# A change to a kernel

A Trainium2 kernel in raw Bass. Each change is traced through the code before it is run; then its result is given, and at the end why.

## The inputs

From the reference program:

~~~python
D_MODEL = 2048
BATCH = 1
SEQ = 256
DEPTH = 1
MLA_HEADS = 8
QK_NOPE = 128
QK_ROPE = 64
V_HEAD = 128
Q_LORA = 512
KV_LORA = 512
ROPE_THETA = 10000.0
Q_BLOCK = 128
GDN_HEADS = 8
GDN_DK = 128
GDN_DV = 128
CONV_WIDTH = 4
CHUNK = 64
GDN_QK = GDN_HEADS * GDN_DK
GDN_V = GDN_HEADS * GDN_DV
CONV_CH = 2 * GDN_QK + GDN_V
D_FF = ((8 * D_MODEL // 3 + 255) // 256) * 256
EPS = 1e-6
IN_SIZES = (Q_LORA, KV_LORA, QK_ROPE, GDN_QK, GDN_QK, GDN_V, GDN_V, GDN_HEADS, GDN_HEADS, 2 * D_MODEL)
IN_WIDTH = Q_LORA + KV_LORA + QK_ROPE + 2 * GDN_QK + 2 * GDN_V + 2 * GDN_HEADS + 2 * D_MODEL
GRID_W = 64
MIX_WIDTH = D_MODEL
CONV_WIDTH_2 = MIX_WIDTH // 2
NA_HEADS = 16
NA_HEAD_DIM = (MIX_WIDTH - CONV_WIDTH_2) // NA_HEADS
NA_WIDTH = NA_HEADS * NA_HEAD_DIM
CONV_KERNEL = 31
WIN_ROWS_MAX = 8
WIN_COLS = 16
D_FF_2 = 4 * D_MODEL
IN_COLS = 2 * CONV_WIDTH_2 + 3 * NA_WIDTH
RMS_EPS = 1e-6
LN_EPS = 1e-5
NEG_INF = -1e30
_drawn_inputs = setup_inputs
def setup_inputs(seed=0):
    out = dict(first_inputs(seed))
    for name, value in second_inputs(seed + 1).items():
        if name != "x":
            out[name + "_2"] = value
    return out
def setup_inputs(seed=0):
    import zlib
    import numpy as np
    out = dict(_drawn_inputs(seed))
    spreads = {}
    factors = {'b_ada': 4.874,
     'norm_mix': 8.0,
     'norm_ffn': 8.0,
     'q_a_norm': 8.0,
     'kv_a_norm': 8.0,
     'gdn_norm': 8.0,
     'b_dw_2': 4.215,
     'conv_ln_b_2': 7.949,
     'rpb_2': 8.0}
    for name, (base, spread) in spreads.items():
        noise = np.random.default_rng([zlib.crc32(name.encode()), seed]).standard_normal(out[name].shape)
        drawn = base * np.exp(spread * noise) if base else spread * noise
        out[name] = jnp.asarray(drawn.astype(out[name].dtype))
    for name, factor in factors.items():
        out[name] = (out[name] * factor).astype(out[name].dtype)
    return out
~~~

## The kernel

This version passes the check below. Parts that the changes do not touch are left out, as marked.

~~~python
import numpy as np
import concourse.bass as bass
from concourse import mybir
from contextlib import ExitStack
T = 256
NRAW, NEARLY, NHL = 5, 8, 3
LAG, EVLAG, AHEAD = 3, 4, 2
N_TILES = 6848
N_ADA = 192
LATE = [(2, 0), (2, 1), (3, 1), (4, 1), (3, 0), (4, 0), (5, 0), (5, 1)]
WOUT_ORDER = [8, 9, 10, 11, 12, 0, 1, 2, 3, 4, 5, 6, 7, 13, 14, 15]
APART = 5
GROUPS = 4
ROWS_AHEAD = 1
# ... lines 15 to 20 stand in the diff
for _name, _w in (("c", 16), ("b_ada", 96), ("norm_mix", 16), ("norm_ffn", 16), ("q_a_norm", 4), ("kv_a_norm", 4),
                  ("conv_w", 96), ("gdn_norm", 1), ("final_norm", 16), ("pre_mix", 16), ("post_mix", 16),
                  ("pre_mlp", 16), ("post_mlp", 16), ("w_dw", 248), ("b_dw", 8), ("ln_g", 8), ("ln_b", 8),
                  ("A_log", 8), ("dt_bias", 8), ("eps", 2)):
    COLS[_name] = (_n, _w)
# ... lines 26 to 29 left out
for _name, _w in (("ones", 128), ("tri", 128), ("ident", 128), ("rot", 128), ("invf", 1), ("ch", 128),
# ... lines 31 to 64 left out
    def wait_ge(self, *signals):
        for s in signals:
            if s is None:
                continue
            if isinstance(s, list):
                self.wait_ge(*s)
            elif s[1] > self.passed.get(s[0], 0):
                self.e.wait_ge(self.sem[s[0]], s[1])
                self.passed[s[0]] = s[1]
class Walk:
# ... lines 75 to 80 left out
    def do(self, step, sem, *a, n=1, **k):
        at = self.count.get(sem, 0)
        self.count[sem] = at + n
        if step in self.mine:
            self.mine[step](*a, **(dict(k, at=at) if n > 1 else k))
        return (sem, at + n)
    def load(self, step, sem, *a, **k):
        at = self.count.get(sem, 0)
# ... lines 89 to 94 left out
    def later(self, gen, lag=0, gap=LAG):
        self.pending.append([self.tile + lag, gen, gap])
# ... lines 97 to 114 left out
    def need(self, lst, i):
        while lst[i] is None:
            self.force()
        return lst[i]
# ... lines 119 to 122 left out
    def __init__(self, walk, items, free=None):
        self.walk, self.items = walk, items
        self.free = [free for _ in items]
        self.idle = list(range(len(items)))
    def get(self):
        while not self.idle:
            self.walk.force()
        i = self.idle.pop(0)
        return i, self.items[i], self.free[i]
    def release(self, i, *signals):
        self.free[i] = list(signals)
        assert i not in self.idle
        self.idle.append(i)
def run(gen):
    for _ in gen:
# ... lines 138 to 160 left out
def program(nc, xT, pos, cols_d, consts_d, wada, wst, bias_d, gain_d, out, log):
# ... lines 162 to 167 left out
    add, sub, mult = ALU.add, ALU.subtract, ALU.mult
    ctx = ExitStack()
    with ctx:
# ... lines 171 to 177 left out
        H2 = sb("H2", [128, 16, 512], f32r)
# ... lines 179 to 184 left out
        TV = sb("TV", [128, 4, 256])
        TE = sb("TE", [128, 3, 256])
        RS = sb("RS", [128, 3, 256])
        SQ = sb("SQ", [128, 2, 256])
        ADA = sb("ADA", [128, 1024])
        X = sb("X", [128, 16, 256])
        B1 = sb("B1", [128, 24, 256])
        B2 = sb("B2", [128, 24, 256])
        B3 = sb("B3", [128, 8, 256])
        BANK = [ctx.enter_context(nc.psum_tensor(f"BK{i}", [128, 512], f32)) for i in range(8)]
        S = {n: ctx.enter_context(nc.semaphore("s_" + n)) for n in SIGNALS + LOADS}
        def raw_at(slot):
            return RAW[:, slot, :] if slot < NRAW else EARLY[:, slot - NRAW, :]
        def col(name, j=0, w=1):
            return CO[:, COLS[name][0] + j:COLS[name][0] + j + w]
        def cn(name, a=0, b=None):
            o, w = CONSTS[name]
            return CN[:, o + a:o + (w if b is None else b)]
# ... lines 203 to 208 left out
        def m28(x):
            return x.rearrange("p (m h) -> p m h", m=2)
# ... lines 211 to 217 left out
        KPE, COS, SIN, F, Q = (B3[:, i, :] for i in (0, 2, 3, 4, 5))
        KPES = (B3[:, 0, :], B3[:, 1, :])
        BA, GS = B3[:, 4, :], B3[:, 5, :]
        def gs(o, w=16):
            return GS[:, o:o + w]
        BA_T, BETA, SPX, SPE, GG, GC, GL, BG, DK = (gs(0, 32), gs(32), gs(48), gs(64), gs(80), gs(96), gs(112), gs(128), gs(144))
        EA = GS[:, 160:168]
        KBG, KDEC, VB, AT, LT, CT, MM_, MT = (pair(X, 2 * i) for i in range(8))
        SS, DD, EG, QG, UU = pair(B2, 16), pair(B2, 18), pair(B2, 20), pair(B2, 22), pair(B3, 6)
        SM = SC[:, 64:256]
        FP = SC[:, 48:64]
        RQ, RV = SC[:, 0:2], SC[:, 2:4]
# ... lines 230 to 235 stand in the diff
        BB = [B2[:, 13 + i, :] for i in range(4)]
        MEAN = B2[:, 17, :]
        Y = [B2[:, i, :] for i in range(16)]
        Z = [B1[:, i, :] for i in (8, 9, 10, 11, 16, 17, 18, 19)]
        YA = [B2[:, i, :] for i in range(16)]
        YT = B2[:, 0:16, :].rearrange("p a t -> p (a t)").rearrange("p (m n) -> p m n", m=2)
        GAIN = B1[:, 0:8, :].rearrange("p a t -> p (a t)")
        SQT = [pair(B1, 8 + 2 * i) for i in range(8)]
# ... lines 244 to 252 left out
        def sync(e):
# ... lines 254 to 256 left out
            def load_consts(a, b, free):
                q.wait_ge(free)
                e.dma_start(CN[:, a:b], consts_d[:, a:b]).then_inc(S["consts"], 16)
            def load_x(i):
                e.dma_start(X[:, 4 * i:4 * i + 4, :], xT[:, 4 * i:4 * i + 4, :]).then_inc(S[f"x{i}"], 16)
            def load_x2(i, free):
                q.wait_ge(free)
                e.dma_start(X[:, 4 * i:4 * i + 4, :], xT[:, 4 * i:4 * i + 4, :]).then_inc(S["xr"], 16)
# ... lines 265 to 284 left out
        def tensor(e):
# ... lines 286 to 300 left out
            def tile_tokens(u, i, bks, H, k, first, last, lo, h, free, at):
# ... lines 302 to 309 left out
            def x_turn(bk, m, g, ready, free):
# ... lines 311 to 314 left out
            def direct(slot, i, bk, o, k, last, raw, h, free):
# ... lines 316 to 318 left out
            def c_spread(bk, i, c, consts, free):
                q.wait_ge(c, consts, free)
                for n in range(4):
                    r = e.matmul(bk[:, 128 * n:128 * n + 128], SC[:, 4 * i + n:4 * i + n + 1].broadcast_to([128, 128]), cn("ident"), start=True, stop=True)
                r.then_inc(S["pre_p"], 1)
# ... lines 324 to 329 stand in the diff
                if tail:
                    q.wait_ge(tail)
                    r = e.matmul(bk[:, 0:256], cn("ones"), SQ[:, 1, :], start=False, stop=True)
                r.then_inc(S["st_p"], 1)
            def spin(bk, n, free):
                q.wait_ge(free)
                for i in range(n):
                    r = e.matmul(bk[:, 0:256], cn("ones"), CN[:, 0:256], start=True, stop=True)
                r.then_inc(S["spin"], 1)
            def acc2_sum(bk, squares, free):
                q.wait_ge(squares, free)
                e.matmul(bk[:, 0:256], cn("ones"), ACC2, start=True, stop=True).then_inc(S["st_p"], 1)
            def rope_turn(bk, src, ready, free):
                q.wait_ge(ready, free)
                e.matmul(bk[:, 0:256], cn("rot"), src, start=True, stop=True).then_inc(S["ev_p"], 1)
            def kpe_swap(bk, ready, free):
                q.wait_ge(ready, free)
                e.matmul(bk[:, 0:256], cn("ident", -64, 64), KPE, start=True, stop=True).then_inc(S["ev_p"], 1)
            def ba_turn(bk, ready, free):
# ... lines 349 to 352 left out
            def cumulate(bk, gates, free):
                q.wait_ge(gates, free)
                e.matmul(bk[:, 0:16], cn("tri"), GG, start=True, stop=True)
                e.matmul(bk[:, 16:32], cn("ch"), GG, start=True, stop=True).then_inc(S["l2_p"], 1)
            def row_sum(bk, n, t, first, last, square, free):
                q.wait_ge(square, free)
                e.matmul(bk[:, 0:256], cn("slide", 7 - n, 135 - n), t, start=first, stop=last).then_inc(S["l2_p"], 1)
# ... lines 360 to 409 left out
            def mla_scores(bk, qb, o, qn, kn, qp, qt, kt, pt, kpe, free):
                q.wait_ge(qt, kt, pt, kpe, free)
# ... lines 412 to 433 left out
            def conv_sum(bk, ready, free):
                q.wait_ge(ready, free)
                for j in range(8):
                    r = e.matmul(bk[:, 0:256], cn("ones"), CA[j], start=(j == 0), stop=(j == 7))
                r.then_inc(S["cv_p"], 1)
            def conv_square_sum(bk, a, square, free):
                q.wait_ge(square, free)
# ... lines 441 to 447 stand in the diff
                      conv_sum=conv_sum, conv_square_sum=conv_square_sum))
        def scalar(e):
            q = Engine(e, S)
            def c_sigmoid(cols):
                q.wait_ge(cols)
                e.activation(SC[:, 16:32], col("c", 0, 16), ACT.Sigmoid).then_inc(S["pre_a"], 1)
            def half_row(i, src, ready, free):
                q.wait_ge(ready, free)
                e.activation(ADA[:, 512 * i:512 * i + 512], src, ACT.Copy).then_inc(S["mod_a"], 1)
            def modulated(j, mod, x):
                q.wait_ge(mod, x)
                e.activation(HF[j], X[:, j, :], ACT.Identity, bias=MOD[:, j:j + 1], scale=SC[:, 32 + j:33 + j]).then_inc(S["ev_a"], 1)
            def hi(u, slot, raw, used):
                q.wait_ge(raw, used)
                e.activation(HI[:, u % NHL, :], raw_at(slot), ACT.Copy).then_inc(S["hi"], 1)
            def copy_sum(dst, src, done, free):
                q.wait_ge(done, free)
                e.activation(dst, src, ACT.Copy).then_inc(S["ev_a"], 1)
            def split_hi(hi, src, bias, scale, ready, free):
                q.wait_ge(ready, free)
                if bias is not None:
                    e.activation(hi, src, ACT.Identity, bias=bias).then_inc(S["ev_a"], 1)
                else:
                    e.activation(hi, src, ACT.Copy, scale=1.0 if scale is None else scale).then_inc(S["ev_a"], 1)
            def tanh(dst, src, scale, ready, free=None):
                q.wait_ge(ready, free)
                e.activation(dst, src, ACT.Tanh, scale=scale).then_inc(S["ev_a"], 1)
            def sigmoid(dst, src, ready, free):
                q.wait_ge(ready, free)
                e.activation(dst, src, ACT.Sigmoid).then_inc(S["ev_a"], 1)
# ... lines 478 to 483 stand in the diff
            def gained(dst, src, scale, ready):
                q.wait_ge(ready)
                e.activation(dst, src, ACT.Copy, scale=scale).then_inc(S["ev_a"], 1)
            def root_table():
                e.preload_act_table_set("natural_log_exp_and_others")
            def root_guess(y, src, scale, eps, ready, at):
                q.wait_ge(ready)
                e.activation(y, src, ACT.Ln, scale=scale, bias=CO[0:y.shape[0], eps:eps + 1]).then_inc(S["st_a"], 1)
                q.wait_ge(("st_a", at + 1))
                e.activation(y, y, ACT.Exp, scale=-0.5).then_inc(S["st_a"], 1)
# ... lines 494 to 509 stand in the diff
                e.activation(BG, GC, ACT.Exp).then_inc(S["l2_a"], 1)
            def row_square(t, src, ready, free):
                q.wait_ge(ready, free)
                e.activation(t, src, ACT.Square).then_inc(S["l2_a"], 1)
            def soft_exp(p, c, ready):
                q.wait_ge(ready)
                e.activation(p, p, ACT.Exp, bias=SM[:, c:c + 1], accum_out=SM[:, c + 1:c + 2]).then_inc(S["at_a"], 1)
            def padded(dst, bk, done, free, at):
                q.wait_ge(done, free)
                e.activation(dst[0:64, 0, :], bk[0:64, 0:256], ACT.Copy).then_inc(S["at_a"], 1)
                e.activation(dst[64:128, 1, :], bk[64:128, 0:256], ACT.Copy).then_inc(S["at_a"], 1)
            def soft_scale(p, c, share):
                q.wait_ge(share)
                e.activation(p, p, ACT.Copy, scale=SM[:, c + 2:c + 3]).then_inc(S["at_a"], 1)
            def tap_first(dst, src, o, ready, weights):
                q.wait_ge(ready, weights)
                e.activation(dst, src, ACT.Copy, scale=CO[:, o + 3:o + 4]).then_inc(S["ev_a"], 1)
            def conv_first(j, ready, free, weights):
                q.wait_ge(ready, free, weights)
                o = COLS["w_dw"][0] + 31 * j
                e.activation(CA[j], UP[:, j, 0:256], ACT.Identity, bias=col("b_dw", j), scale=CO[:, o:o + 1]).then_inc(S["cv_a"], 1)
            def turned_rows(dst, src, scale, done, free):
                q.wait_ge(done, free)
# ... lines 533 to 535 left out
            def turned(dst, src, done, free):
                q.wait_ge(done, free)
                e.activation(dst, src, ACT.Copy).then_inc(S["at_a"], 1)
            def g_exp(dst, src, ready, free=None):
                q.wait_ge(ready, free)
                e.activation(dst, src, ACT.Exp).then_inc(S["gd_a"], 1)
            def g_copy(dst, src, done, free):
                q.wait_ge(done, free)
                e.activation(dst, src, ACT.Copy).then_inc(S["gd_a"], 1)
            def conv_square(a, ready):
                q.wait_ge(ready)
                e.activation(B1[:, a:a + 4, :], B1[:, 9 + a:13 + a, :], ACT.Square).then_inc(S["cv_a"], 1)
            def conv_affine(t, j, ready, free):
                q.wait_ge(ready, free)
                e.activation(t, CA[j], ACT.Identity, scale=col("ln_g", j), bias=col("ln_b", j)).then_inc(S["cv_a"], 1)
            def conv_tanh(y, t, ready, free):
# ... lines 552 to 558 stand in the diff
            def c_silu(ready, cols):
                q.wait_ge(ready, cols)
                e.tensor_tensor(SC[:, 0:16], SC[:, 16:32], col("c", 0, 16), mult).then_inc(S["pre_v"], 1)
            def halve(name, n, cols):
                q.wait_ge(cols)
                e.tensor_scalar(col(name, 0, n), col(name, 0, n), 0.5, None, mult).then_inc(S["pre_v"], 1)
            def norm_product(cols):
                q.wait_ge(cols)
                e.tensor_tensor(FP, col("final_norm", 0, 16), col("pre_mix", 0, 16), mult).then_inc(S["pre_v"], 1)
# ... lines 568 to 570 left out
            def unit_dot(slot, row, dst, start, raw, ready):
                q.wait_ge(raw, ready)
                e.tensor_tensor_reduce(raw_at(slot), raw_at(slot), row, 1.0, start, mult, add, dst).then_inc(S["ada"], 1)
            def x_scaled(j, norm, x):
                q.wait_ge(norm, x)
                e.tensor_tensor(X[:, j, :], X[:, j, :], RS[:, 0, :], mult).then_inc(S["ad_v"], 1)
            def mod_row(j, sums, cols):
                q.wait_ge(sums, cols)
                e.scalar_tensor_tensor(SC[:, 32 + j:33 + j], MOD[:, 16 + j:17 + j], 1.0, col("norm_mix", j), add, mult).then_inc(S["mod_v"], 1)
            def lo(u, slot, hi, used):
                q.wait_ge(hi, used)
                e.tensor_tensor(LO[:, u % NHL, :], raw_at(slot), HI[:, u % NHL, :].bitcast(f32), sub).then_inc(S["lo"], 1)
            def sum_halves(dst, bk, t, copied, free):
                q.wait_ge(copied, free)
                e.tensor_tensor(dst, bk[:, 0:256], t, add).then_inc(S["ev_v"], 1)
            def angle(pos_in, consts, at):
                q.wait_ge(pos_in, consts)
# ... lines 588 to 608 left out
                    e.scalar_tensor_tensor(lo, src, bias, hi.bitcast(f32), add, sub).then_inc(S["ev_v"], 1)
                elif scale is not None:
                    e.scalar_tensor_tensor(lo, src, scale, hi.bitcast(f32), mult, sub).then_inc(S["ev_v"], 1)
                else:
                    e.tensor_tensor(lo, src, hi.bitcast(f32), sub).then_inc(S["ev_v"], 1)
            def tensors(dst, a, b, op, ready, free=None):
                q.wait_ge(ready, free)
                e.tensor_tensor(dst, a, b, op).then_inc(S["ev_v"], 1)
            def scaled(dst, a, scalar, b, op0, op1, ready, free=None):
                q.wait_ge(ready, free)
                e.scalar_tensor_tensor(dst, a, scalar, b, op0, op1).then_inc(S["ev_v"], 1)
            def root_half(t, src, scale, eps, logged):
                q.wait_ge(logged)
                e.tensor_scalar(t, src, -0.5 * scale, -0.5 * eps, mult, add).then_inc(S["st_v"], 1)
            def root_out(y, t, half, guess, at):
                q.wait_ge(half, guess)
                e.tensor_tensor(t, t, y, mult).then_inc(S["st_v"], 1)
                q.wait_ge(("st_v", at + 1))
                e.tensor_tensor(t, t, y, mult).then_inc(S["st_v"], 1)
                q.wait_ge(("st_v", at + 2))
                e.scalar_tensor_tensor(y, t, 1.5, y, add, mult).then_inc(S["st_v"], 1)
            def total(ready):
                q.wait_ge(ready)
                e.tensor_reduce(VT, SUMT.rearrange("p (m g) -> p m g", m=2), AX, add).then_inc(S["st_v"], 1)
            def stat_product(dst, a, b, ready):
                q.wait_ge(ready)
                e.tensor_tensor(dst, a, b, mult).then_inc(S["st_v"], 1)
            def gain(scale, normname, a, b, mod, cols, free):
                q.wait_ge(mod, cols, free)
                e.scalar_tensor_tensor(SC[:, 32 + a:32 + b], MOD[:, 16 * scale + a:16 * scale + b], 1.0, col(normname, a, b - a), add, mult).then_inc(S["ad_v"], 1)
            def normed(t, j, gained, norm, x, free):
                q.wait_ge(gained, norm, x, free)
                e.scalar_tensor_tensor(t, X[:, j, :], SC[:, 32 + j:33 + j], RS[:, 0, :], mult, mult).then_inc(S["ad_v"], 1)
# ... lines 642 to 646 left out
                e.tensor_tensor(dst, src, COS, mult).then_inc(S["ev_v"], 1)
            def rope_sin(dst, t, bk, turned, cos, free, at):
                q.wait_ge(turned, cos, free)
                e.tensor_tensor(t, bk[:, 0:256], SIN, mult).then_inc(S["ev_v"], 1)
                q.wait_ge(("ev_v", at + 1))
                e.tensor_tensor(dst, dst, t, add).then_inc(S["ev_v"], 1)
            def taps(dst, t, o, first, at):
                q.wait_ge(first)
                for s in (1, 2, 3):
                    q.wait_ge(("ev_v", at + s - 1) if s > 1 else None)
                    e.scalar_tensor_tensor(dst[:, s:256], t[:, 0:256 - s], CO[:, o + 3 - s:o + 4 - s], dst[:, s:256], mult, add).then_inc(S["ev_v"], 1)
# ... lines 658 to 668 stand in the diff
                q.wait_ge(("l2_v", at + 1))
                e.scalar_tensor_tensor(m28(GG), m28(SPX), -1.0, EA.unsqueeze(1).broadcast_to([128, 2, 8]), mult, mult).then_inc(S["l2_v"], 1)
            def cumulated(bk, summed, at):
                q.wait_ge(summed)
                e.tensor_copy(GC, bk[:, 0:16]).then_inc(S["l2_v"], 1)
# ... lines 674 to 679 stand in the diff
            def unit_rows(bk, j, i, scale, spread):
                q.wait_ge(spread)
                e.scalar_tensor_tensor(B1[:, j, :], B1[:, j, :], scale, bk[:, 256 * i:256 * i + 256], mult, mult).then_inc(S["l2_v"], 1)
            def mla_mask(p, ps, qb, scores, free):
                q.wait_ge(scores, free)
                e.scalar_tensor_tensor(p, ps, 192.0 ** -0.5, cn("mm", 128 - 128 * qb, 256), mult, add).then_inc(S["at_v"], 1)
            def na_mask(p, ps, i, scores, bias, free):
                q.wait_ge(scores, bias, free)
                e.scalar_tensor_tensor(p, ps, RQ[:, i % 2:i % 2 + 1], BB[i % 4], mult, add).then_inc(S["at_v"], 1)
# ... lines 689 to 692 left out
            def query_zero(free):
                q.wait_ge(free)
                e.memset(B2[:, 18:22, :], 0.0).then_inc(S["at_v"], 1)
# ... lines 696 to 701 left out
            def soft_share(c, grown):
                q.wait_ge(grown)
                e.reciprocal(SM[:, c + 2:c + 3], SM[:, c + 1:c + 2]).then_inc(S["at_v"], 1)
# ... lines 705 to 729 left out
            def g_less(dst, bk, done, more=None):
                q.wait_ge(done, more)
                e.tensor_tensor(dst, dst, bk, sub).then_inc(S["gd_v"], 1)
# ... lines 733 to 735 left out
            def g_queries(hg, tt, grown, q_in, free):
                q.wait_ge(grown, q_in, free)
                e.tensor_tensor(h4(QG), B1[:, 4 * hg:4 * hg + 4, tt], h4(EG), mult).then_inc(S["gd_v"], 1)
            def g_carry(bk, r0, state, out_done, at):
                q.wait_ge(state, out_done)
                for h in range(4):
                    e.scalar_tensor_tensor(hx(SS, h), hx(SS, h), EG[:, 128 * h + r0 + 63:128 * h + r0 + 64], bk[:, 128 * h:128 * h + 128], mult, add).then_inc(S["gd_v"], 1)
# ... lines 743 to 746 left out
            def conv_tap(j, i, before):
                q.wait_ge(before)
                o = COLS["w_dw"][0] + 31 * j
                e.scalar_tensor_tensor(CA[j], UP[:, j, i:i + 256], CO[:, o + i:o + i + 1], CA[j], mult, add).then_inc(S["cv_v"], 1)
# ... lines 751 to 753 left out
            def conv_rows(a, b, op, ready):
                q.wait_ge(ready)
                e.tensor_tensor(B1[:, 9 + a:13 + a, :], B1[:, 9 + a:13 + a, :], b.unsqueeze(1).broadcast_to([128, 4, 256]), op).then_inc(S["cv_v"], 1)
            def conv_silu(t, y, grown):
                q.wait_ge(grown)
                e.scalar_tensor_tensor(t, y, 1.0, t, add, mult).then_inc(S["cv_v"], 1)
            walk(dict(c_silu=c_silu, halve=halve, norm_product=norm_product, lo=lo, c_row=c_row, unit_dot=unit_dot, x_scaled=x_scaled, mod_row=mod_row, sum_halves=sum_halves,
# ... lines 761 to 767 stand in the diff
                      pad_zero=pad_zero, conv_tap=conv_tap, conv_mean=conv_mean, conv_rows=conv_rows, conv_silu=conv_silu))
        def gpsimd(e):
            q = Engine(e, S)
            def square_add(p, square, free):
                q.wait_ge(square, free)
                e.tensor_tensor(SQ[:, 0, :], SQ[:, 0, :], B3[:, 6 + p, :], add).then_inc(S["st_g"], 1)
            def scaled_square(j, x, free, before, at):
                q.wait_ge(x, free)
                sq = SQ[:, 1, :]
                e.tensor_scalar(sq, X[:, j, :], col("final_norm", j), None, mult).then_inc(S["st_g"], 1)
                q.wait_ge(("st_g", at + 1), before)
                e.tensor_tensor(ACC2 if j == 0 else sq, sq, sq, mult).then_inc(S["st_g"], 1)
                if j:
                    q.wait_ge(("st_g", at + 2))
                    e.tensor_tensor(ACC2, ACC2, sq, add).then_inc(S["st_g"], 1)
            def bias_mask(i, loaded):
                q.wait_ge(loaded)
                e.tensor_tensor(BB[i % 4], BB[i % 4], cn("nm"), add).then_inc(S["at_g"], 1)
            def part_add(dst, t, copied):
                q.wait_ge(copied)
                e.tensor_tensor(dst, dst, t, add).then_inc(S["ev_g"], 1)
            walk(dict(part_add=part_add, square_add=square_add, scaled_square=scaled_square, bias_mask=bias_mask))
        def walk(mine, log=None):
            w = Walk(mine)
            do, load, later, need, now = w.do, w.load, w.later, w.need, w.now
# ... lines 793 to 795 left out
            tv = Ring(w, [TV[:, i, :] for i in range(4)])
# ... lines 797 to 810 left out
            raw_free, raw_by = [None] * (NRAW + NEARLY), [-1] * (NRAW + NEARLY)
# ... lines 812 to 918 left out
            def copy_out(dst, bk, tok, own, free=None):
                a = do("copy_sum", "ev_a", dst, bk[:, 0:256], tok, free)
                own[0].release(own[1], a)
                return a
# ... lines 923 to 934 left out
            def split(dst, j, src, tok, free=None, bias=None, scale=None):
                hi, lo = dst[:, j, 0:256], dst[:, j, 256:512]
                a = do("split_hi", "ev_a", hi, src, bias, scale, tok, free)
                yield
                return do("split_lo", "ev_v", lo, src, hi, bias, scale, a)
            def rsqrt_steps(y, t, src, scale, eps, *ready, loaded=False):
                if not loaded:
                    do("root_table", "st_a", n=0)
                a = do("root_guess", "st_a", y, src, scale, COLS["eps"][0] + (eps > 5e-6), list(ready), n=2)
                yield
                h = do("root_half", "st_v", t, src, scale, eps, (a[0], a[1] - 1))
                yield
                return do("root_out", "st_v", y, t, h, a, n=3)
            def spin(n):
                bi, bk, fr = mbank.get()
                mbank.release(bi, do("spin", "spin", bk, n, fr))
            class Stats:
                def __init__(self, *waits):
                    self.before = self.body = list(waits)
                    self.first = True
                    self.done = None
                    self.tail = None
                    self.n = 0
                def square(self, src, tok, final=False):
                    if final:
                        self.body = self.before
                        self.tail = self.sq = do("square", "st_a", SQ[:, 1, :], src, tok, self.before)
                        self.before = self.before + [self.tail]
                        return self.tail
                    if self.first:
                        k = self.sq = do("square", "st_a", SQ[:, 0, :], src, tok, self.before)
                        self.first = False
                        self.taken = [self.before, self.before]
                    else:
                        p = self.n % 2
                        self.n += 1
                        k = self.sq = do("square", "st_a", B3[:, 6 + p, :], src, tok, self.taken[p])
                        k = do("square_add", "st_g", p, k, self.before)
                        self.taken[p] = [k]
                    self.before = [k]
                    return k
                def finish_steps(self, n, eps, *waits, y=None):
                    do("root_table", "st_a", n=0)
                    yield
                    bi, bk, fr = mbank.get()
                    m = do("stat_sum", "st_p", bk, self.tail, self.before if self.tail is None else self.body, fr)
                    self.done = m
                    yield
                    v = yield from rsqrt_steps(RS[:, 0, :] if y is None else y, RS[:, 1, :], bk[:, 0:256], 1.0 / n, eps, m, *waits, loaded=True)
                    mbank.release(bi, v)
                    return v
                def finish(self, *a, **k):
                    return whole(self.finish_steps(*a, **k))
            tk_cols = load("load_cols", "cols")
            tk_consts = load("load_consts", "consts", 0, 513, None)
# ... lines 990 to 997 left out
            rs_tok, h_tok = [None], [None] * 16
# ... lines 999 to 1015 left out
            for i in range(4):
                a = do("square", "st_a", XSQ[:, 4 * i:4 * i + 4, :], X[:, 4 * i:4 * i + 4, :], tk_x[i], None)
                for j in range(4 * i, 4 * i + 4):
                    x_stat = do("stat_add", "st_p", xbk, XSQ[:, j, :], j == 0, j == 15, [a, tk_consts], xfr)
# ... lines 1020 to 1022 left out
            def row_unit(j, i):
# ... lines 1024 to 1027 left out
                half = CR[:, 1024 * h:1024 * h + 1024]
# ... lines 1029 to 1051 left out
            def rotary():
# ... lines 1053 to 1062 left out
                a1 = do("sine", "pre_a", SIN, F, k)
# ... lines 1064 to 1066 left out
            CBLK = [*range(8), 8]
            Q03 = [9 + j for h in range(4) for j in (8 + h, h, 16 + h)]
            Q47 = [9 + j for h in range(4, 8) for j in (8 + h, h, 16 + h)]
            FIRST = (CBLK + Q03 + Q47)[:DIRECT]
# ... lines 1071 to 1075 left out
                def release(self, half, *signals):
                    self.used.append(list(signals))
                    if len(self.used) == 2:
                        self.ring.release(self.i, *self.used)
# ... lines 1080 to 1096 left out
                        done_tok[b] = do("direct", "tile", slot, i, bk, 256 * (b % 2), r, r == 15, raw(s), need(hf_tok, r), fr if r == 0 else None)
# ... lines 1098 to 1115 left out
            p1_end = [("tile", w.tile), h_tok[15], r_last, half_tok[0]]
# ... lines 1117 to 1120 left out
            CQ = [X[:, i, :] for i in range(8)]
            RN = {"kpe": None}
            def rope(dst, src, tok):
                yield
                bi, bk, fr = mbank.get()
                m = do("rope_turn", "ev_p", bk, src, [tok, tk_consts], fr)
                i, t, fr2 = tv.get()
                v2 = do("rope_cos", "ev_v", dst, src, m, None)
                yield
                v = do("rope_sin", "ev_v", dst, t, bk, m, tk_cos, [fr2, v2], n=2)
                mbank.release(bi, v)
# ... lines 1132 to 1161 stand in the diff
                k = yield from rope(KPE, BA, k)
                k = do("rope_half", "ev_v", k)
                yield
                bi, b2, fr = mbank.get()
                m = do("kpe_swap", "ev_p", b2, k, fr)
                yield
# ... lines 1168 to 1182 stand in the diff
                    i, t, fr = tv.get()
# ... lines 1184 to 1189 stand in the diff
                    i, t, a = ahead or first(j)
                    v = do("taps", "ev_v", t, B1[:, j, :], COLS["conv_w"][0] + 4 * j, a, n=3)
                    s1 = do("tanh", "ev_a", B1[:, j, :], t, 1.0, v)
                    ahead = first(js[c + 1]) if c < 11 and raw_tok[js[c + 1]] is not None else None
                    yield
                    qkv_tok[j] = do("scaled", "ev_v", B1[:, j, :], B1[:, j, :], 1.0, t, add, mult, s1)
                    tv.release(i, qkv_tok[j])
                    yield
                if ns is Q03:
                    later(qkv_chain(Q47), 0, TAPS[1])
            def scalars():
                bi, bk, fr = mbank.get()
                m = do("ba_turn", "l2_p", bk, need(lin_tok, "ba"), fr)
# ... lines 1203 to 1212 stand in the diff
                m = do("cumulate", "l2_p", bk2, [g_tok, tk_rest[0]], fr)
                yield
                k = do("cumulated", "l2_v", bk2, m, n=3)
                mbank.release(bi, k)
                a = do("gate_exp", "l2_a", k, n=2)
                yield
                lin_tok["sc"] = do("beta_gate", "l2_v", a, a1)
            lin_tok["sc"] = None
# ... lines 1221 to 1259 left out
            def gdn():
# ... lines 1261 to 1265 left out
                for hg in range(2):
# ... lines 1267 to 1270 left out
                    for mt in range(2):
# ... lines 1272 to 1369 left out
                        for cc in range(2):
# ... lines 1371 to 1384 left out
                            oe = do("g_copy", "gd_a", B1[:, 4 * hg:4 * hg + 4, ts], bk5[:, 0:256].rearrange("p (h n) -> p h n", h=4), mo, R["qg"])
# ... lines 1386 to 1390 left out
                            before[n] = [mo, wm]
                        before["EG"] = before["SS"] = [s_tok, mo, R["qg"]]
                    for h in hs:
                        o_tok[h] = oe
                    hg_done[hg] = [s_tok, mo, oe]
                    later(onorm(hg))
            def ev_first(n):
                return ev_c(n) if n < 8 else ev_kpe if n == 8 else ev_qkv(n - 9, False)
# ... lines 1399 to 1413 stand in the diff
            kn_r = Ring(w, [B2[:, 2, :], B2[:, 3, :]], c_used)
            qp_r = Ring(w, [B2[:, 4, :], B2[:, 5, :]], c_used)
            vt_r = Ring(w, [B2[:, 6 + i, :].rearrange("p (m n) -> p m n", m=2) for i in range(3)], c_used)
            mst = {}
# ... lines 1418 to 1420 left out
            def softmax_stages(scores, biasmask, keys, pv, pr, ptr):
# ... lines 1422 to 1433 left out
                def s2(i):
                    pi, p, _, a = mst[i]
# ... lines 1436 to 1637 left out
            x_free = now()
# ... lines 1639 to 1645 left out
            def ev_yb(j):
                def f(bk, tok, own):
                    i, t, fr = tv.get()
                    v = do("scaled", "ev_v", t, GB[j], 1.0, bk[:, 0:256], add, mult, tok, [fr, need(gb_tok, j)])
                    own[0].release(own[1], v)
                    yield
                    v = do("tensors", "ev_v", t, t, YA[j], add, v, need(ya_tok, j))
                    yield
                    m_tok[j] = yield from split(H1, j, t, v, h1_free, scale=0.5)
                    tv.release(i, m_tok[j])
                return f
            run(blocks(H2, gdn_tok, 8, "w_o_gdn", 0, [(j, ev_yb(j)) for j in range(5)]))
# ... lines 1658 to 1664 stand in the diff
                        more = [extra, need(mod_tok, 2 * gate + j // 8), x_tok[j]]
                        scalar = MOD[:, 16 * gate + j:16 * gate + j + 1]
                        if wide:
                            i, t, fr = tv.get()
                            k = yield from raw_sum(t, bk, tok, own, fr)
                            yield
                            x_tok[j] = do("scaled", "ev_v", X[:, j, :], t, scalar, X[:, j, :], mult, add, k, more)
                            tv.release(i, x_tok[j])
# ... lines 1673 to 1690 left out
            h_tok = [None] * 16
# ... lines 1692 to 1749 left out
            ST = Stats(Sp.done)
# ... lines 1751 to 1868 left out
            SY = Stats()
# ... lines 1870 to 1973 left out
            ST = SY
# ... lines 1975 to 2007 left out
            h_tok = [None] * 16
# ... lines 2009 to 2011 left out
            def mlp_rows():
                bi, bk, fr = mbank.get()
                due, behind = [], []
                def sums():
# ... lines 2016 to 2054 left out
            ST = Stats()
# ... lines 2056 to 2108 left out
                    tok = do("tile_tokens", "tile", u, i, bks, H2, k, k == 0, k == 15, lo_tok[u], need(f_tok, k), frs if k == 0 else None, n=4)
# ... lines 2110 to 2158 left out
def kernel(**inp):
# ... lines 2160 to 2162 left out
    I = {k: np.asarray(v) for k, v in inp.items()}
# ... lines 2164 to 2166 left out
    kpe = w_in[:, 1024:1088]
    ba = w_in[:, 5184:5200]
# ... lines 2169 to 2229 left out
~~~

## The check

Each version is built for the chip and then run in the instruction-level simulator with its race detector on. The run must end, and the outputs must be finite and agree with the reference within bounds. A version can fail by a data race, a semaphore race, a deadlock, NaN or inf, wrong values, a read of memory that it has not written, or a refusal by the build. The simulator fills memory that was never written with NaN and refuses most reads of bytes that still belong to an earlier tile.

## Change 1, to the kernel above

~~~diff
--- before.py
+++ after.py
@@ -15,6 +15,7 @@
 DIRECT = 16
 HAND = 4
 TAPS = (5, 10)
+LAT = (1, 0, 4, 14, 11, 26)
 N_STORES = 8
 COLS = {}
 _n = 0
@@ -230,6 +231,9 @@
         HF = [B2[:, i, :] for i in range(16)]
         CR = B2[:, 16:24, :].rearrange("p a t -> p (a t)")
         XSQ = B1[:, 0:16, :]
+        LSQ = B2[:, 0:8, :]
+        LSUM = SQ[:, 0:2, :].rearrange("p a t -> p (a t)")
+        LRS = RS[:, 0:2, :].rearrange("p a t -> p (a t)")
         R12, R1, ACC2 = B3[:, 0, :], B3[:, 1, :], B3[:, 2, :]
         UP = B1[:, 0:9, :].rearrange("p a t -> p (a t)")[:, 0:8 * 286].rearrange("p (j n) -> p j n", j=8)
         CA = [B1[:, 9 + j, :] for j in range(8)]
@@ -324,6 +328,9 @@
             def stat_add(bk, t, first, last, square, free):
                 q.wait_ge(square, free)
                 e.matmul(bk[:, 0:256], cn("ones"), t, start=first, stop=last).then_inc(S["st_p"], 1)
+            def latent_sum(bk, sums, consts, free):
+                q.wait_ge(sums, consts, free)
+                e.matmul(bk[:, :], cn("ones"), LSUM, start=True, stop=True).then_inc(S["st_p"], 1)
             def stat_sum(bk, tail, squares, free):
                 q.wait_ge(squares, free)
                 r = e.matmul(bk[:, 0:256], cn("ones"), SQ[:, 0, :], start=True, stop=tail is None)
@@ -441,7 +448,7 @@
                 for j in range(a, a + 4):
                     r = e.matmul(bk[:, 0:256], cn("ones"), B1[:, j, :], start=(j == 0), stop=(j == 7))
                 r.then_inc(S["cv_p"], 1)
-            walk(dict(tile=tile, tile_tokens=tile_tokens, x_turn=x_turn, direct=direct, c_spread=c_spread, spin=spin, stat_add=stat_add, stat_sum=stat_sum, acc2_sum=acc2_sum, rope_turn=rope_turn, kpe_swap=kpe_swap, ba_turn=ba_turn,
+            walk(dict(tile=tile, tile_tokens=tile_tokens, x_turn=x_turn, direct=direct, c_spread=c_spread, spin=spin, stat_add=stat_add, latent_sum=latent_sum, stat_sum=stat_sum, acc2_sum=acc2_sum, rope_turn=rope_turn, kpe_swap=kpe_swap, ba_turn=ba_turn,
                       cumulate=cumulate, row_sum=row_sum, spread=spread, g_spread=g_spread, g_heads=g_heads, g_turn=g_turn,
                       g_turn_mt=g_turn_mt, g_pair=g_pair, g_ws=g_ws, g_state=g_state, g_out=g_out, turn=turn,
                       mla_scores=mla_scores, mla_values=mla_values, norm_turn=norm_turn, na_scores=na_scores, na_values=na_values,
@@ -478,6 +485,12 @@
             def square(dst, src, ready, free):
                 q.wait_ge(ready, free)
                 e.activation(dst, src, ACT.Square).then_inc(S["st_a"], 1)
+            def latent_square(half, copied, free):
+                q.wait_ge(copied, free)
+                e.activation(LSQ[:, 4 * half:4 * half + 4, :], X[:, 4 * half:4 * half + 4, :], ACT.Square).then_inc(S["st_a"], 1)
+            def latent_hi(half, normed, free):
+                q.wait_ge(normed, free)
+                e.activation(H2[:, 4 * half:4 * half + 4, 0:256], X[:, 4 * half:4 * half + 4, :], ACT.Copy).then_inc(S["ev_a"], 1)
             def square_sum(c, src, ready):
                 q.wait_ge(ready)
                 e.activation(SQT[c], src, ACT.Square, accum_out=SUMT[:, c:c + 1]).then_inc(S["st_a"], 1)
@@ -494,16 +507,13 @@
             def sine(dst, src, ready, before=None):
                 q.wait_ge(ready, before)
                 e.activation(dst, src, ACT.Sin).then_inc(S["pre_a"], 1)
-            def beta(ready):
-                q.wait_ge(ready)
-                e.activation(m28(BETA), BA_T.rearrange("p (m h) -> p m h", m=2)[:, :, 0:8], ACT.Sigmoid).then_inc(S["l2_a"], 1)
-            def softplus(ready, at):
-                e.preload_act_table_set("natural_log_exp_and_others")
+            def soft_gates(ready, at):
                 q.wait_ge(ready)
                 e.activation(SPE, SPE, ACT.Exp, scale=-1.0).then_inc(S["l2_a"], 1)
+                e.activation(BETA, BETA, ACT.Exp).then_inc(S["l2_a"], 1)
+                e.activation(EA, col("A_log", 0, 8), ACT.Exp).then_inc(S["l2_a"], 1)
                 q.wait_ge(("l2_a", at + 1))
                 e.activation(SPE, SPE, ACT.Ln, bias=1.0).then_inc(S["l2_a"], 1)
-                e.activation(EA, col("A_log", 0, 8), ACT.Exp).then_inc(S["l2_a"], 1)
             def gate_exp(ready, at):
                 q.wait_ge(ready)
                 e.activation(DK, DK, ACT.Exp).then_inc(S["l2_a"], 1)
@@ -552,7 +562,7 @@
                 q.wait_ge(ready, free)
                 e.activation(y, t, ACT.Tanh, scale=0.5).then_inc(S["cv_a"], 1)
             walk(dict(c_sigmoid=c_sigmoid, half_row=half_row, modulated=modulated, hi=hi, copy_sum=copy_sum, split_hi=split_hi, tanh=tanh, sigmoid=sigmoid, square=square,
-                      gained=gained, square_sum=square_sum, root_table=root_table, root_guess=root_guess, sine=sine, beta=beta, softplus=softplus, gate_exp=gate_exp, row_square=row_square,
+                      gained=gained, latent_square=latent_square, latent_hi=latent_hi, square_sum=square_sum, root_table=root_table, root_guess=root_guess, sine=sine, soft_gates=soft_gates, gate_exp=gate_exp, row_square=row_square,
                       soft_exp=soft_exp, soft_scale=soft_scale, tap_first=tap_first, conv_first=conv_first, padded=padded, turned_rows=turned_rows, turned=turned, g_exp=g_exp, g_copy=g_copy, conv_square=conv_square, conv_affine=conv_affine, conv_tanh=conv_tanh))
         def vector(e):
             q = Engine(e, S)
@@ -658,11 +668,17 @@
             def ba_copy(bk, turned, free):
                 q.wait_ge(turned, free)
                 e.tensor_copy(BA_T.rearrange("p (m h) -> p m h", m=2), bk[:, 0:256].rearrange("p (m n) -> p m n", m=2)[:, :, 64:80]).then_inc(S["l2_v"], 1)
-            def softplus_in(ready, at):
+            def soft_in(ready, at):
                 q.wait_ge(ready)
                 e.tensor_tensor(m28(SPX), BA_T.rearrange("p (m h) -> p m h", m=2)[:, :, 8:16], col("dt_bias", 0, 8).unsqueeze(1).broadcast_to([128, 2, 8]), add).then_inc(S["l2_v"], 1)
+                e.tensor_scalar(m28(BETA), BA_T.rearrange("p (m h) -> p m h", m=2)[:, :, 0:8], -1.0, 80.0, mult, ALU.min).then_inc(S["l2_v"], 1)
                 q.wait_ge(("l2_v", at + 1))
                 e.scalar_tensor_tensor(SPE, SPX, -1.0, SPX, mult, ALU.max).then_inc(S["l2_v"], 1)
+            def beta(grown, at):
+                q.wait_ge(grown)
+                e.tensor_scalar(BETA, BETA, 1.0, None, add).then_inc(S["l2_v"], 1)
+                q.wait_ge(("l2_v", at + 1))
+                e.reciprocal(BETA, BETA).then_inc(S["l2_v"], 1)
             def decay_log(soft, at):
                 q.wait_ge(soft)
                 e.scalar_tensor_tensor(SPX, SPX, 0.0, SPE, ALU.max, add).then_inc(S["l2_v"], 1)
@@ -674,6 +690,20 @@
                 e.tensor_copy(GL, bk[:, 16:32]).then_inc(S["l2_v"], 1)
                 q.wait_ge(("l2_v", at + 2))
                 e.tensor_tensor(DK, GL, GC, sub).then_inc(S["l2_v"], 1)
+            def bank_copy(dst, src, done, free):
+                q.wait_ge(done, free)
+                e.tensor_copy(dst, src).then_inc(S["ev_v"], 1)
+            def latent_pairs(squares):
+                q.wait_ge(squares)
+                rows = LSQ.rearrange("p (h r) t -> p h (r t)", h=2)
+                e.tensor_tensor(rows[:, :, 0:512], rows[:, :, 0:512], rows[:, :, 512:1024], add).then_inc(S["st_v"], 1)
+            def latent_total(pairs, free):
+                q.wait_ge(pairs, free)
+                rows = LSQ.rearrange("p (h r) t -> p h (r t)", h=2)
+                e.tensor_tensor(SQ[:, :, :], rows[:, :, 0:256], rows[:, :, 256:512], add).then_inc(S["st_v"], 1)
+            def latent_lo(half, rounded):
+                q.wait_ge(rounded)
+                e.tensor_tensor(H2[:, 4 * half:4 * half + 4, 256:512], X[:, 4 * half:4 * half + 4, :], H2[:, 4 * half:4 * half + 4, 0:256].bitcast(f32), sub).then_inc(S["ev_v"], 1)
             def beta_gate(grown, beta):
                 q.wait_ge(grown, beta)
                 e.tensor_tensor(BG, BG, BETA, mult).then_inc(S["l2_v"], 1)
@@ -761,7 +791,7 @@
                       angle=angle, angle_turn=angle_turn, angle_clip=angle_clip, angle_cos=angle_cos,
                       split_lo=split_lo, tensors=tensors, scaled=scaled, root_half=root_half, root_out=root_out,
                       stat_product=stat_product, total=total, gain=gain, normed=normed, rope_cos=rope_cos, rope_half=rope_half, rope_sin=rope_sin, taps=taps,
-                      ba_copy=ba_copy, softplus_in=softplus_in, decay_log=decay_log, cumulated=cumulated, beta_gate=beta_gate,
+                      ba_copy=ba_copy, soft_in=soft_in, beta=beta, decay_log=decay_log, bank_copy=bank_copy, latent_pairs=latent_pairs, latent_total=latent_total, latent_lo=latent_lo, cumulated=cumulated, beta_gate=beta_gate,
                       unit_rows=unit_rows, mla_mask=mla_mask, norm_column=norm_column, query_zero=query_zero, value_zero=value_zero, na_mask=na_mask, soft_max=soft_max, soft_share=soft_share,
                       g_zero=g_zero, g_columns=g_columns, g_decay=g_decay, g_lower=g_lower, g_product=g_product,
                       g_level0=g_level0, g_level=g_level, g_less=g_less, g_rows=g_rows, g_queries=g_queries, g_carry=g_carry,
@@ -1132,30 +1162,39 @@
                 tv.release(i, v)
                 return v
             cq_tok = [None] * 8
-            SQS = [Stats(x_stat), None]
+            H2_tok = [None] * 16
+            latent = {"sum": None, "root": None}
             def ev_c(j):
                 def f(bk, tok, own):
                     cq_tok[j] = copy_out(CQ[j], bk, tok, own, x_used)
                     yield
-                    while j > 3 and SQS[0].done is None:
+                return f
+            def latents():
+                for half in range(2):
+                    while cq_tok[4 * half + 3] is None:
                         yield
-                    if j == 4:
-                        SQS[1] = Stats(*SQS[0].before, SQS[0].done)
-                    SQS[j // 4].square(CQ[j], cq_tok[j])
-                    if j % 4 == 3:
-                        yield
-                        yield from cnorm(j // 4)
-                return f
-            H2_tok = [None] * 16
-            def cnorm(half):
-                k = yield from SQS[half].finish_steps(512, 1e-6, *([h_tok[15]] if half == 0 else [need(H2_tok, 3)]))
-                name = "q_a_norm" if half == 0 else "kv_a_norm"
-                for j in range(4):
-                    i, t, fr = tv.get()
-                    c = do("scaled", "ev_v", t, CQ[4 * half + j], col(name, j), RS[:, 0, :], mult, mult, k, fr)
-                    yield
-                    H2_tok[4 * half + j] = yield from split(H2, 4 * half + j, t, c, raw_free[NRAW:])
-                    tv.release(i, H2_tok[4 * half + j])
+                    a = do("latent_square", "st_a", half, cq_tok[4 * half + 3], p1_end)
+                do("root_table", "st_a", n=0)
+                yield
+                v = do("latent_pairs", "st_v", a)
+                latent["sum"] = do("latent_total", "st_v", v, x_stat)
+                for _ in range(LAT[0]):
+                    yield
+                bi, bk, fr = mbank.get()
+                m = do("latent_sum", "st_p", bk, latent["sum"], tk_consts, fr)
+                yield
+                r = yield from rsqrt_steps(LRS, LSUM, bk[:, :], 1.0 / 512, 1e-6, m, h_tok[15], loaded=True)
+                latent["root"] = r
+                mbank.release(bi, r)
+                for half, name in ((0, "q_a_norm"), (1, "kv_a_norm")):
+                    for j in range(4):
+                        c = do("scaled", "ev_v", CQ[4 * half + j], CQ[4 * half + j], col(name, j), RS[:, half, :], mult, mult, r, a)
+                        if j % 2:
+                            yield
+                    h = do("latent_hi", "ev_a", half, c, raw_free[NRAW:])
+                    yield
+                    yield
+                    H2_tok[4 * half:4 * half + 4] = [do("latent_lo", "ev_v", half, h)] * 4
             def ev_kpe(bk, tok, own):
                 k = lin_tok["ba"] = copy_out(BA, bk, tok, own, tk_cos)
                 yield
@@ -1168,15 +1207,16 @@
                 RN["kpe"] = do("copy_sum", "ev_a", KPES[1], b2[:, 0:256], m, tk_cos)
                 mbank.release(bi, RN["kpe"])
             qkv_tok = [None] * 24
-            lin_tok = {"ba": None}
+            lin_tok = {"ba": None, "soft": None}
             raw_tok = [None] * 24
             def ev_qkv(j, wide):
                 def f(bk, tok, own):
-                    if wide:
+                    if not wide:
+                        raw_tok[j] = do("bank_copy", "ev_v", B1[:, j, :], bk, tok, x_stat)
+                        own[0].release(own[1], raw_tok[j])
+                        yield
+                    else:
                         raw_tok[j] = yield from raw_sum(B1[:, j, :], bk, tok, own, x_stat)
-                    else:
-                        raw_tok[j] = copy_out(B1[:, j, :], bk, tok, own, x_stat)
-                        yield
                 return f
             def qkv_chain(ns):
                 def first(j):
@@ -1184,6 +1224,8 @@
                     return i, t, do("tap_first", "ev_a", t, B1[:, j, :], COLS["conv_w"][0] + 4 * j, [raw_tok[j], fr], cw_tok)
                 js = [n - 9 for n in ns]
                 ahead = None
+                while lin_tok["soft"] is None or latent["root"] is None:
+                    yield
                 for c, j in enumerate(js):
                     while raw_tok[j] is None:
                         yield
@@ -1203,10 +1245,12 @@
                 yield
                 k = do("ba_copy", "l2_v", bk, m, tk_cos)
                 mbank.release(bi, k)
-                a1 = do("beta", "l2_a", k)
-                k2 = do("softplus_in", "l2_v", k, n=2)
-                a2 = do("softplus", "l2_a", k2, n=3)
-                yield
+                k2 = do("soft_in", "l2_v", k, n=3)
+                yield
+                a2 = do("soft_gates", "l2_a", k2, n=4)
+                lin_tok["soft"] = a2
+                yield
+                a1 = do("beta", "l2_v", (a2[0], a2[1] - 2), n=2)
                 g_tok = do("decay_log", "l2_v", a2, n=2)
                 yield
                 bi, bk2, fr = mbank.get()
@@ -1399,15 +1443,17 @@
             for b, n in enumerate(FIRST):
                 own, bk, _ = held[b // 2]
                 later(ev_first(n)(bk[:, 256 * (b % 2):256 * (b % 2) + 256], done_tok[b | 1], (own, b % 2)))
-            later(scalars(), 16, 14)
+                if n == 8:
+                    later(latents(), 0, LAT[2])
+            later(scalars(), LAT[3], LAT[4])
             later(l2norm(0), 64, 6)
-            later(qkv_chain(Q03), 20, TAPS[0])
+            later(qkv_chain(Q03), LAT[5], TAPS[0])
             later(gdn(), 96, HAND)
             for n in REST:
                 run(block(H1, h_tok, 0, "w_in", 0, n, ev_qkv(n - 9, True), wide=True))
-            while None in (cq_tok[7], RN["kpe"], lin_tok["ba"]):
+            while None in (latent["root"], RN["kpe"], lin_tok["ba"]):
                 w.force()
-            c_used = [cq_tok[7], RN["kpe"], lin_tok["ba"], *p1_end]
+            c_used = [latent["sum"], RN["kpe"], lin_tok["ba"], *p1_end]
             pr = Ring(w, [B2[:, 11 + i, :] for i in range(4)], c_used)
             ptr = Ring(w, [B2[:, 9, :], B2[:, 10, :]], c_used)
             qn_r = Ring(w, [B2[:, 0, :], B2[:, 1, :]], c_used)
@@ -1658,7 +1704,7 @@
             for j in range(5, 16):
                 run(block(H2, gdn_tok, 8, "w_o_gdn", 0, j, ev_yb(j)))
             x_tok = [None] * 16
-            ST = Stats(SQS[1].done, *x_free)
+            ST = Stats(latent["root"], *x_free)
             def ev_res(gate, ST, extra, wide):
                 def mk(j):
                     def f(bk, tok, own):
~~~

### Trace

1. The hunks in order:
   - A constant `LAT`.
   - Aliases `LSQ` (B2 0..7), `LSUM` (SQ 0..1), `LRS` (RS 0..1).
   - PE step `latent_sum`, semaphore `st_p`, a 512-column output.
   - ScalarE steps `latent_square` (st_a) and `latent_hi` (ev_a).
   - `beta` and `softplus` replaced by `soft_gates`, four increments of l2_a.
   - VectorE steps `soft_in`, `beta`, `bank_copy`, `latent_pairs`, `latent_total`, `latent_lo`.
   - In the walk, `cnorm` and per-block `Stats` become one generator `latents`.
   - Non-wide `ev_qkv` evacuates by VectorE.
   - `qkv_chain` waits for `lin_tok["soft"]` and `latent["root"]`.
   - `scalars` is rewired, lags change, `c_used` and a later `Stats` take new tokens.

2. Squares. Does `latent_square` overwrite HF while PE still reads it? LSQ is B2 slots 0..7, the same bytes as HF[0..7]. The step waits `cq_tok[4 * half + 3]` and `p1_end`, which holds `("tile", w.tile)`, `h_tok[15]`, `r_last` and `half_tok[0]`. The `direct` steps count on `tile`, so the HF reads are over. CR is slots 16..23, outside the range. For the reads of X, `cq_tok[3]` and `cq_tok[7]` are ev_a counts from ScalarE copies, and the evacuations are queued in block order, so the counts include the three earlier copies. Closed.

3. Reduction shapes. `LSQ.rearrange("p (h r) t -> p h (r t)", h=2)` gives [128, 2, 1024]. `latent_pairs` adds columns 512..1023 onto 0..511: rows r0+r2 and r1+r3. `latent_total` adds 256..511 to 0..255 into SQ[128, 2, 256]. Half 0 thus sums CQ 0..3 and half 1 sums CQ 4..7. `latent_pairs` waits on the half-1 square; that st_a count includes half 0. `latent_total` waits on `latent_pairs`, so the same-engine read-after-write, which the Trainium skill's VectorE page says needs a semaphore, has one. SQ's release is `x_stat`, the token the former `Stats(x_stat)` used.

4. Matmul and root. `bk[:, :]` is 512 fp32 columns, 2 KiB, one bank, with start and stop true. `root_guess` writes LRS after `m` and `h_tok[15]`, so the normalisation's use of RS[0] is over. Could `root_half` overwrite LSUM while PE reads it? It waits `(a[0], a[1] - 1)`, the Ln, which itself waited on `m`. That orders the PE read first. `root_out` waits for half and guess and chains three increments. The bank is released on `r`, after both its ScalarE and VectorE readers. Closed.

5. Normalisation. `scaled` writes CQ in place with RS[:, half, :], after `r` and `a`; `a` covers the square's reads. RS[0] holds half 0 and RS[1] half 1, matching `q_a_norm` and `kv_a_norm`. `latent_hi` waits on the last `scaled` of the half; ev_v counts all four. H2's release is `raw_free[NRAW:]`, as in the former split. `latent_lo` waits `h`, then subtracts. H2_tok gets the `latent_lo` token, which follows the hi write, so both parts are ready for a waiter. The shapes are [128, 4, 256] throughout.

6. Later reuse. B2 rings use `c_used`, which now holds `latent["sum"]`, issued after both reads of LSQ. `Stats(latent["root"], *x_free)` guards SQ; `root_out` is its last writer. X is reused by `gdn` (KBG and the rest); its wait lies in left-out lines. H2_tok[7] would cover the X reads as before, since `latent_lo` is the last reader.

7. Gates. `soft_in` issues SPX, BETA, waits at+1, then SPE: three increments, n=3. `soft_gates` waits all three, issues SPE Exp, BETA Exp, EA Exp, waits at+1, Ln: four increments, n=4. `beta` waits `a2[1] - 2`, which is at+2, the BETA Exp. It adds 1, waits at+1, takes the reciprocal. With BETA = min(-b, 80), exp(80) is about 5.5e34, finite in fp32; the result is the sigmoid. `decay_log` waits a2, hence SPE's Ln and EA. `beta_gate` takes the l2_v token of `beta`. The semaphore lists keep one engine per semaphore: l2_a ScalarE, l2_v VectorE, ev_v VectorE.

8. The removed `preload_act_table_set` in softplus: can Exp or Ln run on a wrong set? `g_exp` and `soft_exp` use Exp with no preload beside them, and the skill's ScalarE page says a pass places a load before each activation that needs one. `latents` also issues `root_table`. Closed.

9. Walk progress. Can `qkv_chain` spin forever? Its tokens are set by `scalars` (lag 14) and `latents`, queued separately; neither waits on a qkv token. `latents` waits only on `cq_tok`, set in the first step of `ev_c`. The loop before `c_used` forces until `latent["root"]` exists, and `latent["sum"]` precedes it. Keys `sum`, `root` and `soft` are initialised. Emitted waits name earlier emissions, so no engine cycle appears.

10. `bank_copy`. It waits done_tok[b|1] and x_stat, then writes B1[j]; `tap_first` waits on raw_tok, now ev_v. Both halves of each bank are finished by PE before either read. FIRST has 16 entries: blocks 0..8, then seven qkv. Pairs (0,1)..(6,7) are ScalarE only; (10,11)..(14,15) VectorE only. Pair (8,9) holds kpe, read by ScalarE `copy_sum`, and the first qkv block, read by VectorE. Are these two ordered? No printed wait joins them: kpe waits tk_cos, the other x_stat.

11. That pair is read against read on disjoint columns 0..255 and 256..511 of one bank. Bytes do not overlap and neither writes. The Trainium skill's PSUM page says simultaneous reads by two engines in one bank and quadrant can collide on hardware. In program time, kpe's copy is the ninth ScalarE evacuation with an extra wait on tk_cos, while the qkv copy may start first on VectorE, so overlap is possible, not certain. Whether the race detector counts two reads is not settled by the printed lines.

12. Weighing. Every write is ordered against its readers, values and counts agree, and the walk progresses. The riskiest new access that closes is LSUM's overwrite in `root_half`, closed by the wait on the Ln after `m`. The residue is the read-read sharing of bank pair (8,9), a conflict only if reads are checked and they overlap. The forecast is a pass, with a bank conflict as the main alternative.

Verdict before the run: it passes the check (chance of passing: 68 in 100).

### Result

The version failed with a data race.

~~~text
PsumBankConflict: PSUM bank conflict (core 0): DVE READ(BK5) and the earlier Activation READ(BK5) both use PSUM bank 5, partitions 0-31, and nothing orders them: the earlier instruction is Activation instruction #55 and engine DVE is only synchronized with Activation instructions through #46.
Prior Instruction I-2401 : ACT Activation wait:S[s_pre_a]>=3 out=[dt.float32@B3_set+1024:[[2048, 128], [1, 256]]] in=[dt.float32@BK5_set:[[512, 128], [1, 256]], 0, 1, 0] func=ActivationFunctionType.Copy  update:S[s_ev_a]++1
Current Instruction I-7055 : DVE TensorCopy wait:S[s_st_p]>=16 out=[dt.float32@B1_set+2048:[[6144, 128], [1, 256]]] in=[dt.float32@BK5_set+256:[[512, 128], [1, 256]]]  update:S[s_ev_v]++1
~~~

## Trying a fix

Steps 10 and 11 found it: BK5 holds pair (8,9). I-2401, Activation #55, is kpe's `copy_sum` into BA; I-7055 is `bank_copy` into `B1[:, 8, :]`, reading from column 256. DVE knows Activation only through #46. `bank_copy` must also wait for `lin_tok["ba"]`.

~~~diff
--- before.py
+++ after.py
@@ -1213,5 +1213,7 @@
                 def f(bk, tok, own):
                     if not wide:
-                        raw_tok[j] = do("bank_copy", "ev_v", B1[:, j, :], bk, tok, x_stat)
+                        while lin_tok["ba"] is None:
+                            yield
+                        raw_tok[j] = do("bank_copy", "ev_v", B1[:, j, :], bk, tok, [x_stat, lin_tok["ba"]])
                         own[0].release(own[1], raw_tok[j])
                         yield
~~~

`lin_tok["ba"]` is the count of kpe's `copy_sum`, so the VectorE read of BK5 starts after the ScalarE read ends. The other printed non-wide pairs each use one engine. The wait names an instruction emitted earlier, so no cycle arises, and no count or buffer changes. The remaining risk is a second fault that this one hid, likely in the reuse of X or H2 in left-out lines. Chance of passing: 82 in 100.

The patched version passed the check.

The run confirms that joining the VectorE copy to kpe's copy clears the conflict, and no second fault showed; the patched version was not run on a chip. The patch cures the fault and keeps `bank_copy` on VectorE. It gives up the overlap of the two reads of the shared bank. All seven qkv copies name the wait, though only `j == 8` shares that bank, so a condition on `j` would do.

## Why change 1 failed

The Trainium skill's PSUM page has the deciding rule: two engines in one bank and quadrant must be ordered, reads against reads and disjoint columns included. Before the change both halves left through `copy_out` on ScalarE, one in-order queue, so no wait was needed. The page reports `PSUM_COLLISION` and wrong read data on trn2 when such reads overlap, so a chip is exposed; this kernel on a chip was not run.

The trace in hindsight. Step 10 found the exact pair and the missing wait. Step 11 then let it go: "Whether the race detector counts two reads is not settled by the printed lines." The PSUM page it cited already counts reads against reads and disjoint columns, and the result reports such a pair as a data race. Step 11's weighing of whether the reads would overlap in time was beside the point for the check, since the message turns on missing order.

Step 12 repeated the error, calling the pair "a conflict only if reads are checked and they overlap" and ranking it below a pass. Step 10's facts were enough, with that page's rule, to forecast the failure.

To carry over. When an evacuation moves to another engine, list every access, read or write, to its PSUM bank and 32-partition quadrant, and check that any two by different engines are ordered; two unordered reads at disjoint columns of one bank and quadrant already conflict.
